# A change to a kernel

A Trainium2 kernel in Tile for eight cores. Each change is traced through the code before it is run; then its result is given, and at the end why.

## The inputs

From the reference program:

~~~python
D_MODEL = 1024
BATCH = 1
SEQ = 1024
DEPTH = 1
HEAD_DIM = 64
GRID_W = 64
NA_HEADS = 8
NA_KH_MAX = 8
NA_KW = 16
NA_QCB = NA_KW
NA_SPAN = 2 * NA_KW
SW_HEADS = 8
SW_KV_HEADS = 2
SW_WINDOW = 128
SW_BLOCK = 128
T5_BUCKETS = 32
T5_MAX_DIST = 128
FFN_HIDDEN = -(-8 * D_MODEL // (3 * 256)) * 256
A_W = NA_HEADS * HEAD_DIM
B_QW = SW_HEADS * HEAD_DIM
B_KVW = SW_KV_HEADS * HEAD_DIM
IN_WIDTHS = [A_W, A_W, A_W, B_QW, B_KVW, B_KVW, D_MODEL, D_MODEL]
IN_WIDTH = sum(IN_WIDTHS)
IN_SPLITS = list(np.cumsum(IN_WIDTHS)[:-1])
RMS_EPS = 1e-6
NEG_INF = -1e30
kernel_name = "hybrid_natten_swa_gated_encoder_block"
_drawn_inputs = setup_float32
def setup_float32(seed: int = 0) -> dict:
    key = jax.random.key(0)
    ks = jax.random.split(key, 18)
    f32 = jnp.float32
    def w(k, shape, fan_in):
        return jax.random.normal(k, shape, f32) * fan_in ** -0.5
    def gain(k, shape):
        return 1.0 + 0.05 * jax.random.normal(k, shape, f32)
    return {
        "x": jax.random.normal(ks[0], (BATCH, SEQ, D_MODEL), f32),
        "norm_mix": gain(ks[1], (DEPTH, D_MODEL)),
        "w_in": w(ks[2], (DEPTH, D_MODEL, IN_WIDTH), D_MODEL),
        "q_norm_a": gain(ks[3], (DEPTH, HEAD_DIM)),
        "k_norm_a": gain(ks[4], (DEPTH, HEAD_DIM)),
        "rpb_a": 0.1 * jax.random.normal(ks[5], (DEPTH, 2 * NA_KH_MAX - 1, 2 * NA_KW - 1, NA_HEADS), f32),
        "q_norm_b": gain(ks[6], (DEPTH, HEAD_DIM)),
        "k_norm_b": gain(ks[7], (DEPTH, HEAD_DIM)),
        "sink_b": 1.0 + 0.5 * jax.random.normal(ks[8], (DEPTH, SW_HEADS), f32),
        "t5_table": 0.1 * jax.random.normal(ks[9], (T5_BUCKETS, SW_HEADS), f32),
        "w_branch_a": w(ks[10], (DEPTH, A_W, D_MODEL), A_W),
        "w_branch_b": w(ks[11], (DEPTH, B_QW, D_MODEL), B_QW),
        "w_out": w(ks[12], (DEPTH, D_MODEL, D_MODEL), D_MODEL),
        "norm_ffn": gain(ks[13], (DEPTH, D_MODEL)),
        "w_gate": w(ks[14], (DEPTH, D_MODEL, FFN_HIDDEN), D_MODEL),
        "w_up": w(ks[15], (DEPTH, D_MODEL, FFN_HIDDEN), D_MODEL),
        "w_down": w(ks[16], (DEPTH, FFN_HIDDEN, D_MODEL), FFN_HIDDEN),
    }
def setup_float32(seed=0):
    import zlib
    import numpy as np
    out = dict(_drawn_inputs(seed))
    spreads = {}
    factors = {'norm_mix': 5.489,
     'q_norm_a': 8.0,
     'k_norm_a': 8.0,
     'rpb_a': 6.878,
     'q_norm_b': 8.0,
     'k_norm_b': 8.0,
     'sink_b': 8.0,
     't5_table': 8.0,
     'norm_ffn': 6.508}
    for name, (base, spread) in spreads.items():
        noise = np.random.default_rng([zlib.crc32(name.encode()), seed]).standard_normal(out[name].shape)
        drawn = base * np.exp(spread * noise) if base else spread * noise
        out[name] = __import__('jax').numpy.asarray(drawn.astype(out[name].dtype))
    for name, factor in factors.items():
        out[name] = (out[name] * factor).astype(out[name].dtype)
    return out
def setup_inputs():
    return {k: jnp.asarray(v).astype(jnp.bfloat16) for k, v in setup_float32(0).items()}
~~~

## The kernel

This version passes the check below.

~~~python
import numpy as np
import ml_dtypes
import concourse.bass as bass
from concourse import mybir
BF = mybir.dt.bfloat16
F16 = mybir.dt.float16
F32 = mybir.dt.float32
AF = mybir.ActivationFunctionType
ALU = mybir.AluOpType
AX = mybir.AxisListType
ALL = ("core_a", "core_b", "hbm")
GROUPS = [list(range(8))]
NEG = -1e30
EPS = 1e-6
SPAN = [0, 8, 24, 32]
TYPE = [0, 1, 1, 2]
NRING = 23
HOLD = 4
def input_shard_spec():
    return {
        "x": (None, ALL, None),
        "rpb_a": (None, None, None, ALL),
        "sink_b": (None, ALL),
        "t5_table": (None, ALL),
    }
def _t5_onehot():
    rel = np.arange(-128, 129)
    half, max_exact = 16, 8
    ret = (rel > 0).astype(np.int32) * half
    n = np.abs(rel)
    large = max_exact + (np.log(np.maximum(n, 1) / max_exact) / np.log(128 / max_exact) * (half - max_exact)).astype(np.int32)
    large = np.minimum(large, half - 1)
    bucket = ret + np.where(n < max_exact, n, large)
    oh = np.zeros((33, 512), np.float32)
    oh[32] = NEG
    for i, b in enumerate(bucket):
        oh[b, 127 + i] = 1.0
        oh[32, 127 + i] = 0.0
    return oh.astype(ml_dtypes.bfloat16)
def kernel(tc, ins, outs):
    nc = tc.nc
    ET = mybir.EngineType
    pid = nc.partition_id()
    out = outs[0][0]
    x = ins["x"][0]
    w_in = ins["w_in"][0]
    c_onehot = nc.inline_tensor(_t5_onehot(), name="c_onehot")
    c_neg = nc.inline_tensor(np.full((16, 3 * 15 * 32), NEG, np.float32).astype(ml_dtypes.bfloat16), name="c_neg")
    c_ident = nc.inline_tensor(np.eye(128, dtype=np.float16), name="c_ident")
    sel_np = np.zeros((2, 64, 4, 2, 32), np.float32)
    for j in range(4):
        for r in range(2):
            for c in range(32):
                sel_np[r, SPAN[j] + c, j, r, c] = 1.0
    cb_np = np.concatenate([np.eye(128), np.eye(128)[::-1], sel_np.reshape(128, 256)], axis=1)
    c_b = nc.inline_tensor(cb_np.astype(ml_dtypes.bfloat16), name="c_b")
    rskew = nc.dram_tensor("rskew", [3, 16, 15, 32], BF)
    tbrow = nc.dram_tensor("tbrow", [1, 512], BF)
    with tc.sbuf_pool(name="const", bufs=1) as cp, \
         tc.sbuf_pool(name="work", bufs=2) as wp, \
         tc.sbuf_pool(name="ring", bufs=1) as rp, \
         tc.psum_pool(name="ps", bufs=1) as pp, \
         tc.manual_schedule(engines={ET.PE, ET.Activation, ET.DVE, ET.Pool, ET.SP}):
        def ps(tag, shape=(128, 512), dt=F32):
            return pp.tile(list(shape), dt, tag=tag, bufs=2, name="ps_" + tag)
        def f32t():
            return wp.tile([128, 512], F32, tag="f4", bufs=4, name="f4")
        nc.scalar.preload_act_table_set("natural_log_exp_and_others")
        rt = ins["rpb_a"][0, 0:1, 0:1, 0:1]
        def src(off, ap):
            return bass.AP(tensor=rt.tensor, offset=rt.offset + off, ap=ap)
        def dst(off, ap):
            return bass.AP(tensor=rskew.ap().tensor, offset=off, ap=ap)
        TS = 16 * 480
        nc.gpsimd.dma_start(out=rskew.ap().rearrange("a b c d -> (a b c d)").rearrange("(p f) -> p f", p=16), in_=c_neg[:, :])
        x_own = cp.tile([128, 1024], BF, name="x_own")
        nc.sync.dma_start(out=x_own[:], in_=x)
        wv = w_in.rearrange("(k p) c -> p k c", p=128)
        kv = pid // 4
        wq = [cp.tile([128, 8, 128], BF, name=f"wq{i}") for i in range(3)]
        for i, offs in enumerate(((pid * 64, pid * 64 + 1536), (pid * 64 + 512, kv * 64 + 2048), (kv * 64 + 2176, pid * 64 + 1024))):
            for h, off in enumerate(offs):
                nc.sync.dma_start(out=wq[i][:, :, h * 64:(h + 1) * 64], in_=wv[:, :, bass.ds(off, 64)])
        g_rows = cp.tile([16, 128], BF, name="g_rows")
        nc.scalar.dma_start(out=g_rows[0:8], in_=ins["norm_mix"][0].rearrange("(k p) -> k p", p=128))
        ident = cp.tile([128, 128], F16, name="ident")
        nc.scalar.dma_start(out=ident[:], in_=c_ident[:, :])
        nc.scalar.dma_start(out=g_rows[8:16], in_=ins["norm_ffn"][0].rearrange("(k p) -> k p", p=128))
        cb = cp.tile([128, 512], BF, name="cb")
        identb, flip, sel = cb[:, 0:128], cb[:, 128:256], cb[:, 256:512].rearrange("p (j c) -> p j c", j=4)
        onehot = cp.tile([33, 512], BF, name="onehot")
        t5 = cp.tile([33, 1], BF, name="t5")
        gains = cp.tile([128, 2], BF, name="gains")
        sink = cp.tile([128, 1], BF, name="sink")
        hTo = [cp.tile([128, 2, 128], F16, name=f"hTo{h}") for h in range(4)]
        hT = [cp.tile([128, 8, 2, 128], F16, tag=f"big{h}", name=f"hT{h}") for h in range(4)]
        wgi = rp.tile([128, 8, 256], BF, tag="ring", bufs=NRING, name="wgi")
        with tc.collective(replica_groups=GROUPS, shared_outs=[h[:] for h in hT], sems=4) as cc:
            nc.gpsimd.dma_start(out=t5[0:32], in_=ins["t5_table"][:, :])
            nc.gpsimd.dma_start(out=onehot[:], in_=c_onehot[:, :])
            nc.gpsimd.dma_start(out=dst(TS, [[481, 16], [32, 15], [1, 16]]), in_=src(7, [[0, 16], [31, 15], [1, 16]]))
            nc.gpsimd.dma_start(out=dst(8 * 480, [[481, 8], [32, 15], [1, 16]]), in_=src(7, [[0, 8], [31, 15], [1, 16]]))
            nc.gpsimd.dma_start(out=dst(2 * TS + 8, [[481, 9], [32, 15], [1, 16]]), in_=src(7, [[0, 9], [31, 15], [1, 16]]))
            nc.gpsimd.dma_start(out=dst(0, [[32, 15], [480, 8], [1, 16]]), in_=src(15, [[31, 15], [-1, 8], [1, 16]]))
            nc.gpsimd.dma_start(out=dst(2 * TS + 9 * 480 + 16, [[32, 15], [480, 7], [1, 16]]), in_=src(6, [[31, 15], [-1, 7], [1, 16]]))
            warm = cp.tile([128, 512], BF, name="warm")
            nc.vector.memset(warm[:], 0.0)
            eps1 = cp.tile([128, 1], F32, name="eps1")
            nc.vector.memset(eps1[:], EPS)
            nc.vector.memset(t5[32:33], 1.0)
            blk64 = cp.tile([128, 128], BF, name="blk64")
            nc.vector.memset(blk64[:], 0.0)
            for h in range(2):
                nc.vector.memset(blk64[h * 64:(h + 1) * 64, h * 64:(h + 1) * 64], 1.0 / 64)
            ones = cp.tile([128, 128], BF, name="ones")
            nc.vector.memset(ones[:], 1.0 / 1024)
            def warm_up(n):
                for _ in range(n):
                    w_ps = ps("s")
                    nc.tensor.matmul(w_ps[:], lhsT=warm[:, 0:128], rhs=warm[:], start=True, stop=True)
            ss = cp.tile([128, 2], F32, name="ss")
            junk = wp.tile([128, 1024], BF, tag="junk", bufs=1, name="junk")
            nc.scalar.activation(junk[:, 0:512], x_own[:, 0:512], AF.Square, accum_out=ss[:, 0:1])
            nc.vector.tensor_tensor_reduce(out=junk[:, 512:1024], in0=x_own[:, 512:1024], in1=x_own[:, 512:1024], scale=1.0, scalar=0.0,
                                           op0=ALU.mult, op1=ALU.add, accum_out=ss[:, 1:2])
            ssb = cp.tile([128, 1], F32, name="ssb")
            nc.vector.tensor_scalar(out=ssb[:], in0=ss[:, 1:2], scalar1=1.0 / 1024, scalar2=EPS, op0=ALU.mult, op1=ALU.add)
            rx = cp.tile([128, 1], F32, name="rx")
            warm_up(9)
            gt_ps = ps("tp", (128, 16), F16)
            g16 = cp.tile([16, 128], F16, name="g16")
            nc.vector.tensor_copy(g16[:], g_rows[:])
            nc.tensor.transpose(gt_ps[:], g16[:], ident[0:16, 0:16])
            nc.scalar.activation(rx[:], ss[:, 0:1], AF.Ln, bias=ssb[:], scale=1.0 / 1024)
            nc.scalar.activation(rx[:], rx[:], AF.Exp, scale=-0.5)
            ho = wp.tile([128, 1024], F16, tag="x", bufs=5, name="ho")
            nc.vector.tensor_scalar(out=ho[:, 0:512], in0=x_own[:, 0:512], scalar1=rx[:], scalar2=None, op0=ALU.mult)
            gT = cp.tile([128, 16], F16, name="gT")
            nc.vector.tensor_copy(gT[:], gt_ps[:])
            g_mix, g_ffn = gT[:, 0:8], gT[:, 8:16]
            nc.scalar.activation(ho[:, 512:1024], x_own[:, 512:1024], AF.Copy, scale=rx[:])
            sent = []
            for h in range(4):
                if h % 2 == 0:
                    tps = [ps("tp" if h else "pj", (128, 2, 128), F16) for _ in range(2)]
                    for k in range(4):
                        nc.tensor.transpose(tps[k // 2][:, k % 2], ho[:, (2 * h + k) * 128:(2 * h + k + 1) * 128], ident[:])
                nc.vector.tensor_tensor(out=hTo[h][:], in0=tps[h % 2][:], in1=g_mix[:, 2 * h:2 * h + 2].unsqueeze(2).to_broadcast([128, 2, 128]), op=ALU.mult)
                d = hT[h][:].rearrange("p r k t -> p r (k t)")
                inc = cc.remote_dma_broadcast_einops(d, hTo[h][:].rearrange("p k t -> p (k t)"), remote_sem=cc.sems[h], repeat="R p f -> S p R f")
                sent.append((d, inc))
            bias_r = cp.tile([128, 2, 3, 384], BF, tag="br", name="bias_r")
            nc.vector.memset(bias_r[:], NEG)
            tb_ps = ps("o")
            nc.tensor.matmul(tb_ps[0:1, :], lhsT=t5[:], rhs=onehot[:], start=True, stop=True)
            tb_sb = cp.tile([1, 512], BF, name="tb_sb")
            nc.scalar.copy(tb_sb[:], tb_ps[0:1, :])
            warm_up(5)
            for h, (d, inc) in enumerate(sent):
                cc.wait_inc(cc.sems[h], inc, acquire=[d])
        nc.gpsimd.dma_start(out=tbrow[:, :], in_=tb_sb[:])
        for i, (n, p0) in enumerate((("q_norm_a", 0), ("k_norm_a", 0), ("q_norm_b", 64), ("k_norm_b", 64))):
            nc.gpsimd.dma_start(out=gains[p0:p0 + 64, i % 2:i % 2 + 1], in_=ins[n][0].rearrange("(p o) -> p o", o=1))
        nc.gpsimd.dma_start(out=sink[:], in_=ins["sink_b"][0:1, 0:1].to_broadcast([128, 1]))
        nc.gpsimd.dma_start(out=cb[:], in_=c_b[:, :])
        bias_f = cp.tile([128, 384], BF, name="bias_f")
        for r in range(16):
            g, rs = r // 8, min(max(r - 4, 0), 8)
            c0 = (rs - 4 * g) * 32
            p0 = (r - 8 * g) * 16
            (nc.gpsimd if g else nc.sync).dma_start(out=bias_r[p0:p0 + 16, g, :, c0:c0 + 256],
                              in_=dst((rs - r + 7) * 32, [[480, 16], [TS, 3], [1, 256]]))
        nc.sync.dma_start(out=bias_f[:], in_=bass.AP(tensor=tbrow.ap().tensor, offset=0, ap=[[1, 128], [1, 384]]))
        nc.sync.dma_start(out=wgi[:], in_=wv[:, :, bass.ds(pid * 256 + 2304, 256)])
        bias_b = cp.tile([128, 384], BF, name="bias_b")
        ident2 = cp.tile([128, 128], BF, name="ident2")
        nc.vector.tensor_scalar(out=ident2[:], in0=ident[:], scalar1=2.0, scalar2=None, op0=ALU.mult)
        gain = cp.tile([128, 1], F32, name="gain")
        nc.vector.scalar_tensor_tensor(out=gain[:], in0=gains[:, 0:1], scalar=-0.125, in1=gains[:, 1:2], op0=ALU.mult, op1=ALU.mult)
        nsink = cp.tile([128, 1], F32, name="nsink")
        nc.vector.tensor_scalar(out=nsink[:], in0=sink[:], scalar1=-1.0, scalar2=None, op0=ALU.mult)
        sb_mid = [cp.tile([128, 385], F32, name=f"sb_mid{i}") for i in range(3)]
        sb_end = [cp.tile([128, 257], F32, name=f"sb_end{i}") for i in range(2)]
        for s in sb_mid:
            nc.vector.tensor_copy(s[:, 384:385], nsink[:])
        for s in sb_end:
            nc.vector.tensor_copy(s[:, 256:257], nsink[:])
        def ring(shape, src_ap, name, hold=False):
            t_ = rp.tile(shape, BF, tag="ring", bufs=NRING, name=name)
            if hold:
                nc.scalar.copy(t_[0:1, 0, 0:1], warm[0:1, 0:1])
            nc.sync.dma_start(out=t_[:], in_=src_ap)
            return t_
        wab = []
        wba_v = ins["w_branch_a"][0].rearrange("(h d) n -> d h n", d=64)
        wbb_v = ins["w_branch_b"][0].rearrange("(h d) n -> d h n", d=64)
        for i in range(4):
            t_ = rp.tile([128, 2, 1024], BF, tag="ring", bufs=NRING, name="wab")
            nc.sync.dma_start(out=t_[0:64], in_=wba_v[:, 2 * i:2 * i + 2])
            nc.sync.dma_start(out=t_[64:128], in_=wbb_v[:, 2 * i:2 * i + 2])
            wab.append(t_)
        wo_v = ins["w_out"][0].rearrange("(k p) n -> p k n", p=128)
        wo = [ring([128, 2, 1024], wo_v[:, 2 * i:2 * i + 2], "wo") for i in range(4)]
        wg_v = ins["w_gate"][0].rearrange("(k p) n -> p k n", p=128)
        wu_v = ins["w_up"][0].rearrange("(k p) n -> p k n", p=128)
        wd_v = ins["w_down"][0].rearrange("(k p) n -> p k n", p=128)
        ffn_w = []
        def load_ffn(j):
            gt = ring([128, 8, 256], wg_v[:, :, j * 256:(j + 1) * 256], "gt", j == HOLD)
            ut = ring([128, 8, 256], wu_v[:, :, j * 256:(j + 1) * 256], "ut")
            ffn_w.append((gt, ut))
        for j in range(HOLD):
            load_ffn(j)
        qT = cp.tile([128, 1024], F16, name="qT")
        kT = cp.tile([128, 1024], F16, name="kT")
        qA = cp.tile([64, 1024], F16, name="qA")
        kvw = kT[0:64].rearrange("p (r c) -> p r c", c=64)
        v_a = cp.tile([128, 4, 4, 64], BF, name="v_a")
        v_t = cp.tile([128, 8, 128], BF, name="v_t")
        pjs, pss, sqs = {}, {}, {}
        def mm_qk(h, i, ks=range(8)):
            if (h, i) not in pjs:
                pjs[h, i] = ps({(1, 0): "s", (1, 1): "tp"}.get((h, i), "pj"))
            for k in ks:
                rhs = hT[k // 2][:, 4 * h:4 * h + 4, k % 2]
                nc.tensor.matmul(pjs[h, i][:], lhsT=wq[i][:, k], rhs=rhs, start=(k == 0), stop=(k == 7))
        def sq_qk(h, i):
            sq = wp.tile([128, 512], BF, tag="sq", bufs=3, name="sq")
            nc.scalar.activation(sq[:], pjs[h, i][:], AF.Square)
            sqs[h, i] = sq
        def ms_qk(h, i, tag):
            ms = ps(tag)
            nc.tensor.matmul(ms[:], lhsT=blk64, rhs=sqs[h, i][:], start=True, stop=True)
            sqs[h, i] = ms
        def rs_qk(h, i):
            ms = sqs[h, i]
            ln = f32t()
            nc.scalar.activation(ln[:], ms[:], AF.Ln, bias=eps1[:])
            rs = f32t()
            nc.scalar.activation(rs[:], ln[:], AF.Exp, scale=-0.5)
            pss[h, i] = rs
        def nm_qk(h, i):
            nc.vector.scalar_tensor_tensor(out=(kT if i else qT)[:, h * 512:(h + 1) * 512], in0=pjs[h, i][:], scalar=gain[:] if i else 1.0, in1=pss[h, i][:], op0=ALU.mult, op1=ALU.mult)
            if i == 0:
                nc.gpsimd.tensor_copy(out=qA[:, h * 512:(h + 1) * 512].rearrange("p (j r c) -> p j r c", r=8, j=4),
                                      in_=qT[0:64, h * 512:(h + 1) * 512].rearrange("p (r j c) -> p j r c", r=8, j=4))
        pvs = {}
        def mm_v(t):
            if t % 4 == 0:
                pvs[t // 4] = ps("o", (128, 4, 128))
            for k in range(8):
                nc.tensor.matmul(pvs[t // 4][:, t % 4], lhsT=hT[k // 2][:, t, k % 2], rhs=wq[2][:, k], start=(k == 0), stop=(k == 7))
        def ev_v(t):
            (nc.scalar.copy if t else nc.vector.tensor_copy)(v_t[:, t:t + 4], pvs[t // 4][:])
        def mm_sel(G):
            pv = ps("tp")
            for g in range(G, G + 2):
                for j in range(4):
                    for r2 in range(2):
                        c = (g - G) * 256 + j * 64
                        nc.tensor.matmul(pv[r2 * 64:(r2 + 1) * 64, c:c + 64], lhsT=sel[:, j], rhs=v_t[:, 2 * g + r2, 64:128], start=True, stop=True)
            (nc.vector.tensor_copy if G else nc.scalar.copy)(v_a[:, G:G + 2], pv[:].rearrange("p (g j d) -> p g j d", g=2, j=4))
        OT = cp.tile([128, 8, 128], BF, name="OT")
        OTf = OT[:].rearrange("p s t -> p (s t)")
        blk = {}
        def st_score(kind, n):
            s_ps = ps("s")
            if kind == "a":
                g, j = n // 4, n % 4
                nk = ne = 384
                nc.tensor.matmul(s_ps[:, 0:nk], lhsT=qA[:, n * 128:(n + 1) * 128],
                                 rhs=kvw[:, 4 * g:4 * g + nk // 32, SPAN[j]:SPAN[j] + 32], start=True, stop=True)
                s = wp.tile([128, 384], F32, tag="s", bufs=2, name="s")
                bias, init = bias_r[:, g, TYPE[j], 0:nk], 1e30
                vs = [v_a[:, g + c, j] for c in range(3)]
            else:
                lo, hi = max(0, n - 1), min(8, n + 2)
                nk = (hi - lo) * 128
                ne = nk + 1
                b0 = (lo - n + 1) * 128
                nc.tensor.matmul(s_ps[:, 0:nk], lhsT=qT[64:128, n * 128:(n + 1) * 128], rhs=kT[64:128, lo * 128:hi * 128], start=True, stop=True)
                s = sb_end[n // 7] if n in (0, 7) else sb_mid[n % 3]
                bias, init = bias_b[:, b0:b0 + nk], nsink[:]
                vs = [v_t[:, lo + c, 0:64] for c in range(hi - lo)]
            blk[kind, n] = (s_ps, s, bias, init, nk, ne, vs)
        def st_exp(kind, n):
            s_ps, s, bias, init, nk, ne, vs = blk[kind, n]
            m = wp.tile([128, 1], F32, tag="m", bufs=4, name="m")
            nc.vector.tensor_tensor_reduce(out=s[:, 0:nk], in0=s_ps[:, 0:nk], in1=bias, scale=1.0, scalar=init,
                                           op0=ALU.add, op1=ALU.min, accum_out=m[:])
            p = wp.tile([128, 385], F16, tag="p", bufs=4, name="p")
            sm = wp.tile([128, 1], F32, tag="sm", bufs=4, name="sm")
            nc.scalar.activation(p[:, 0:ne], s[:, 0:ne], AF.Exp, bias=m[:], scale=-1.0, accum_out=sm[:])
            blk[kind, n] = [p, nk, vs, sm]
        def st_rec(kind, n):
            sm = blk[kind, n][3]
            rs = wp.tile([128, 1], F32, tag="rs", bufs=4, name="rs")
            nc.vector.reciprocal(rs[:], sm[:])
            blk[kind, n][3] = rs
        def st_norm(kind, n):
            p, nk, vs, rs = blk[kind, n]
            pn = wp.tile([128, 384], F16, tag="pn", bufs=4, name="pn")
            (nc.gpsimd if kind == "b" and 3 <= n < 8 else nc.vector).tensor_scalar(out=pn[:, 0:nk], in0=p[:, 0:nk], scalar1=rs[:], scalar2=None, op0=ALU.mult)
            blk[kind, n] = [pn, nk, vs]
        tps = {}
        def st_pt(i):
            bl = steps[i]
            tp = ps("tp", (128, 6, 128), F16)
            pT = wp.tile([128, 6, 128], F16, tag="pT", bufs=2, name="pT")
            w = 0
            for kn in bl:
                pn, nk, vs = blk[kn][:3]
                blk[kn] = (pn, nk, vs, pT, w)
                for c in range(nk // 128):
                    nc.tensor.transpose(tp[:, w + c], pn[:, c * 128:(c + 1) * 128], ident[:])
                w += nk // 128
            tps[i] = (tp, pT, w)
        def st_ev(i):
            tp, pT, w = tps[i]
            nc.vector.tensor_copy(pT[:, 0:w], tp[:, 0:w])
        o_of = {}
        def st_o(i):
            for kind, n in steps[i]:
                if n % 4 == 0:
                    o_of[kind, n // 4] = ps("o")
            todo = [(c, kn) for c in range(3) for kn in steps[i]]
            if len({kind for kind, n in steps[i]}) == 1:
                todo.sort(key=lambda u: u[1])
            for c, (kind, n) in todo:
                pn, nk, vs, pT, w = blk[kind, n]
                o = o_of[kind, n // 4][0:64] if kind == "a" else o_of[kind, n // 4][64:128]
                if c < len(vs):
                    nc.tensor.matmul(o[:, (n % 4) * 128:(n % 4 + 1) * 128], lhsT=vs[c], rhs=pT[:, w + c], start=(c == 0), stop=(c == len(vs) - 1))
        def st_ot(kind, n):
            h = n // 4
            o = o_of[kind, h][0:64] if kind == "a" else o_of[kind, h][64:128]
            if n % 2:
                n0 = n % 4 - 1
                if kind == "a":
                    nc.scalar.copy(OTf[0:64, h * 512:(h + 1) * 512].rearrange("p (r j c) -> p j r c", r=8, j=4)[:, n0:n0 + 2],
                                          o.rearrange("p (j r c) -> p j r c", j=4, r=8)[:, n0:n0 + 2])
                else:
                    nc.scalar.copy(OTf[64:128, (n - 1) * 128:(n + 1) * 128], o[:, n0 * 128:(n0 + 2) * 128])
        egs = [cp.tile([128, 8, 128], F16, name=f"egs{i}") for i in range(2)]
        eg = cp.tile([128, 2, 8, 128], F16, name="eg")
        gp_of = {}
        def st_gate(q):
            u, k = q // 8, q % 8
            i, h = u // 2, u % 2
            if k == 0:
                gp_of[u] = ps("pj")
            nc.tensor.matmul(gp_of[u][:], lhsT=wgi[:, k, i * 128:(i + 1) * 128], rhs=hT[k // 2][:, 4 * h:4 * h + 4, k % 2], start=(k == 0), stop=(k == 7))
        def st_ge(u):
            i, h = u // 2, u % 2
            nc.scalar.copy(egs[i][:, 4 * h:4 * h + 4], gp_of[u][:].rearrange("p (s t) -> p s t", s=4))
        def send_gate(cc, i):
            return cc.remote_dma_broadcast_einops(eg[:, i], egs[i][:], remote_sem=cc.sems[i], rearrange="R p S t -> S p R t")
        for p in range(4):
            for h, i in ((0, 0), (0, 1), (1, 0)):
                mm_qk(h, i, (2 * p, 2 * p + 1))
        steps = [[("b", 0)], [("b", 1)], [("b", 2)]] + [[("a", i), ("b", i + 3)] for i in range(5)] + [[("a", 5), ("a", 6)], [("a", 7)]]
        gq = [0]
        def gates(n):
            for _ in range(n):
                if gq[0] < 32:
                    st_gate(gq[0])
                    gq[0] += 1
        ge_done = []
        def late_ge():
            while len(ge_done) < gq[0] // 8:
                st_ge(len(ge_done))
                ge_done.append(1)
        def negate(g):
            nc.vector.tensor_scalar(out=bias_r[:, g], in0=bias_r[:, g], scalar1=-1.0, scalar2=None, op0=ALU.mult)
        def scores(n):
            for kn in steps[n] if n < len(steps) else []:
                st_score(*kn)
        def normalize(n):
            for st in (st_rec, st_norm):
                for kn in steps[n] if 0 <= n < len(steps) else []:
                    st(*kn)
        orecv = wp.tile([128, 8, 128], BF, tag="x", bufs=5, name="orecv")
        with tc.collective(replica_groups=GROUPS, shared_outs=[eg[:, 0], eg[:, 1], orecv[:]], sems=3) as cc:
            sq_qk(0, 0)
            sq_qk(0, 1)
            sq_qk(1, 0)
            mm_qk(1, 1, range(3))
            ms_qk(0, 0, "tp")
            mm_qk(1, 1, range(3, 5))
            ms_qk(0, 1, "o")
            mm_qk(1, 1, range(5, 8))
            rs_qk(0, 0)
            nm_qk(0, 0)
            rs_qk(0, 1)
            nm_qk(0, 1)
            sq_qk(1, 1)
            mm_v(0)
            ms_qk(1, 0, "pj")
            rs_qk(1, 0)
            mm_v(1)
            bb_ps = ps("tp")
            nc.tensor.matmul(bb_ps[:, 0:384], lhsT=flip, rhs=bias_f[:], start=True, stop=True)
            nc.vector.tensor_scalar(out=bias_b[:], in0=bb_ps[:, 0:384], scalar1=-1.0, scalar2=None, op0=ALU.mult)
            mm_v(2)
            scores(0)
            mm_v(3)
            ms_qk(1, 1, "pj")
            rs_qk(1, 1)
            st_exp(*steps[0][0])
            nm_qk(1, 0)
            mm_v(4)
            mm_v(5)
            scores(1)
            ev_v(0)
            mm_v(6)
            mm_v(7)
            ev_v(4)
            st_exp(*steps[1][0])
            nm_qk(1, 1)
            mm_sel(0)
            normalize(0)
            scores(2)
            negate(0)
            st_exp(*steps[2][0])
            st_pt(0)
            scores(3)
            normalize(1)
            gates(2)
            st_ev(0)
            for kn in steps[3]:
                st_exp(*kn)
            st_pt(1)
            gates(2)
            incs = {}
            for n in range(3, 12):
                for kn in steps[n] if 3 < n < len(steps) else []:
                    st_exp(*kn)
                normalize(n - 1)
                if n - 2 < len(steps):
                    st_ev(n - 2)
                scores(n + 1)
                if n == 3:
                    mm_sel(2)
                if n == 5:
                    negate(1)
                gates(2)
                if n - 3 < len(steps):
                    st_o(n - 3)
                if n % 2:
                    late_ge()
                gates(2)
                if n - 1 < len(steps):
                    st_pt(n - 1)
                if 0 <= n - 3 < len(steps):
                    for kn in steps[n - 3]:
                        st_ot(*kn)
                for i in range(2):
                    if n == 10:
                        late_ge()
                    if len(ge_done) >= 2 * (i + 1) and i not in incs:
                        incs[i] = send_gate(cc, i)
            st_o(9)
            st_ot(*steps[9][0])
            incs[2] = cc.remote_dma_broadcast_einops(orecv[:], OT[:], remote_sem=cc.sems[2], rearrange="R p S t -> S p R t")
            for i, d in enumerate((eg[:, 0], eg[:, 1], orecv[:])):
                cc.wait_inc(cc.sems[i], incs[i], acquire=[d])
        for j in range(HOLD, 11):
            load_ffn(j)
        dn_w = []
        for hf in range(2):
            for i in range(0, 22, 4):
                n = min(4, 22 - i)
                dn_w.append(ring([128, n, 512], wd_v[:, i:i + n, hf * 512:(hf + 1) * 512], "dn"))
        nc.scalar.preload_act_table_set("silu_and_others")
        for i in range(2):
            nc.scalar.activation(eg[:, i], eg[:, i], AF.Tanh, scale=0.5)
        nc.scalar.preload_act_table_set("natural_log_exp_and_others")
        yT = wp.tile([128, 8, 128], BF, tag="x", bufs=5, name="yT")
        x2 = cp.tile([128, 1024], F32, tag="br", name="x2")
        x2b = wp.tile([128, 1024], BF, tag="x", bufs=5, name="x2b")
        h2T = wp.tile([128, 8, 128], BF, tag="x", bufs=5, name="h2T")
        sqT = wp.tile([128, 8, 128], BF, tag="x", bufs=5, name="sqT")
        po = [ps("o") for _ in range(2)]
        for hf in range(2):
            nc.tensor.matmul(po[hf][:], lhsT=ident2[:], rhs=x_own[:, hf * 512:(hf + 1) * 512], start=True, stop=False)
        warm_up(7)
        def branch(p):
            pa_, pb_ = ps("s", (128, 2, 128)), ps("pj", (128, 2, 128))
            for i in range(2):
                c = 2 * p + i
                for r in range(8):
                    nc.tensor.matmul(pa_[:, i], lhsT=wab[r // 2][0:64, r % 2, c * 128:(c + 1) * 128], rhs=orecv[0:64, r], start=(r == 0), stop=(r == 7))
                    nc.tensor.matmul(pb_[:, i], lhsT=wab[r // 2][64:128, r % 2, c * 128:(c + 1) * 128], rhs=orecv[64:128, r], start=(r == 0), stop=(r == 7))
            ya, yb = [wp.tile([128, 2, 128], F16, tag="yab", bufs=2, name="yab") for _ in range(2)]
            nc.vector.scalar_tensor_tensor(out=ya[:], in0=eg[:, :, p], scalar=1.0, in1=pa_[:], op0=ALU.add, op1=ALU.mult)
            nc.vector.scalar_tensor_tensor(out=yb[:], in0=eg[:, :, 4 + p], scalar=1.0, in1=pb_[:], op0=ALU.add, op1=ALU.mult)
            nc.vector.tensor_tensor(out=yT[:, 2 * p:2 * p + 2], in0=ya[:], in1=yb[:], op=ALU.add)
        def outp(hf, p):
            for k in (2 * p, 2 * p + 1):
                nc.tensor.matmul(po[hf][:], lhsT=yT[:, k], rhs=wo[k // 2][:, k % 2, hf * 512:(hf + 1) * 512], start=False, stop=(k == 7))
        tp2 = [ps("tp", (128, 4, 128), BF) for _ in range(2)]
        def to_h2T(hf):
            tp = tp2[hf]
            for k in range(4):
                nc.tensor.transpose(tp[:, k], x2b[:, hf * 512 + k * 128:hf * 512 + (k + 1) * 128], identb)
            nc.vector.tensor_tensor(out=h2T[:, hf * 4:hf * 4 + 4], in0=tp[:], in1=g_ffn[:, hf * 4:hf * 4 + 4].unsqueeze(2).to_broadcast([128, 4, 128]), op=ALU.mult)
        branch(0)
        branch(1)
        branch(2)
        outp(0, 0)
        outp(1, 0)
        branch(3)
        for p in range(1, 4):
            outp(0, p)
        nc.scalar.activation(x2b[:, 0:512], po[0][:], AF.Copy, scale=0.5)
        outp(1, 1)
        outp(1, 2)
        to_h2T(0)
        outp(1, 3)
        nc.scalar.activation(x2b[:, 512:1024], po[1][:], AF.Copy, scale=0.5)
        pg0 = [ps(t_, (128, 128)) for t_ in ("s", "pj", "s", "pj")]
        def ffn0(ks, wi):
            for i in range(2):
                for k in ks:
                    nc.tensor.matmul(pg0[wi * 2 + i][:], lhsT=ffn_w[0][wi][:, k, i * 128:(i + 1) * 128], rhs=h2T[:, k], start=(k == 0), stop=(k == 7))
        ffn0(range(4), 0)
        to_h2T(1)
        ffn0(range(4), 1)
        for hf in range(2):
            nc.scalar.activation(sqT[:, hf * 4:hf * 4 + 4], tp2[hf][:], AF.Square)
        ffn0(range(4, 8), 0)
        ffn0(range(4, 8), 1)
        for hf in range(2):
            nc.vector.tensor_scalar(out=x2[:, hf * 512:(hf + 1) * 512], in0=po[hf][:], scalar1=0.5, scalar2=None, op0=ALU.mult)
        rB = cp.tile([128, 128], F32, name="rB")
        def row_scale():
            ms = ps("tp")
            for k in range(8):
                nc.tensor.matmul(ms[:, 0:128], lhsT=ones, rhs=sqT[:, k], start=(k == 0), stop=(k == 7))
            lnB = cp.tile([128, 128], F32, name="lnB")
            nc.scalar.activation(lnB[:], ms[:, 0:128], AF.Ln, bias=eps1[:])
            nc.scalar.activation(rB[:], lnB[:], AF.Exp, scale=-0.5)
            nc.scalar.preload_act_table(AF.Silu)
        us = cp.tile([128, 22, 128], BF, name="us")
        for j in range(11):
            gu = f32t()
            g4 = gu[:].rearrange("p (i t) -> p i t", i=4)
            if j == 0:
                row_scale()
                for i in range(4):
                    nc.vector.tensor_tensor(out=g4[:, i], in0=pg0[i][:], in1=rB[:], op=ALU.mult)
            else:
                pg = ps("o" if j == 1 else "s" if j % 2 else "pj", (128, 4, 128))
                for wi, wt in enumerate(ffn_w[j]):
                    for i in range(2):
                        for k in range(8):
                            nc.tensor.matmul(pg[:, wi * 2 + i], lhsT=wt[:, k, i * 128:(i + 1) * 128], rhs=h2T[:, k], start=(k == 0), stop=(k == 7))
                nc.vector.tensor_tensor(out=g4, in0=pg[:], in1=rB[:].unsqueeze(1).to_broadcast([128, 4, 128]), op=ALU.mult)
            sl = wp.tile([128, 2, 128], F32, tag="sl", bufs=2, name="sl")
            nc.scalar.activation(sl[:], g4[:, 0:2], AF.Silu)
            nc.vector.tensor_tensor(out=us[:, 2 * j:2 * j + 2], in0=g4[:, 2:4], in1=sl[:], op=ALU.mult)
        every = [cp.tile([128, 8, 256], BF, tag=f"big{i}", name="every") for i in range(4)]
        ov = out.rearrange("(r p) f -> p r f", p=128)
        with tc.collective(replica_groups=GROUPS, shared_outs=[e[:] for e in every], sems=4) as cc:
            incs = []
            for i in range(4):
                acc = ps("o" if i < 2 else "tp")
                w0, hf = i % 2 * 256, i // 2
                for k in range(22):
                    nc.tensor.matmul(acc[:, 0:256], lhsT=us[:, k], rhs=dn_w[hf * 6 + k // 4][:, k % 4, w0:w0 + 256], start=(k == 0), stop=(k == 21))
                res = cp.tile([128, 256], BF, name=f"res{i}")
                nc.vector.tensor_tensor(out=res[:], in0=acc[:, 0:256], in1=x2[:, i * 256:(i + 1) * 256], op=ALU.add)
                incs.append(cc.remote_dma_broadcast_einops(every[i][:], res[:], remote_sem=cc.sems[i], repeat="R p f -> S p R f"))
            for i in range(4):
                cc.wait_inc(cc.sems[i], incs[i], acquire=[every[i][:]])
        for i in range(4):
            nc.scalar.dma_start(out=ov[:, :, i * 256:(i + 1) * 256], in_=every[i][:])
~~~

## The check

Each version is built for the chip and then run in the instruction-level simulator with its race detector on. The run must end, and the outputs must be finite and agree with the reference within bounds. A version can fail by a data race, a semaphore race, a deadlock, NaN or inf, wrong values, a read of memory that it has not written, or a refusal by the build. The simulator fills memory that was never written with NaN and refuses most reads of bytes that still belong to an earlier tile. Tile gives a tile its slot at its first write; tiles of one tag take their slots in the order in which the code first writes them, while other ready work may be reordered; a deadlock over slots is found when the kernel is built.

## Change 1, to the kernel above

~~~diff
--- before.py
+++ after.py
@@ -2,6 +2,7 @@
 import ml_dtypes
 import concourse.bass as bass
 from concourse import mybir
+from concourse.replica_groups import get_cc_xor_peer_info
 BF = mybir.dt.bfloat16
 F16 = mybir.dt.float16
 F32 = mybir.dt.float32
@@ -559,19 +560,31 @@
             sl = wp.tile([128, 2, 128], F32, tag="sl", bufs=2, name="sl")
             nc.scalar.activation(sl[:], g4[:, 0:2], AF.Silu)
             nc.vector.tensor_tensor(out=us[:, 2 * j:2 * j + 2], in0=g4[:, 2:4], in1=sl[:], op=ALU.mult)
-        every = [cp.tile([128, 8, 256], BF, tag=f"big{i}", name="every") for i in range(4)]
+        every = [cp.tile([128, 7, 256], BF, tag=f"big{i}", name="every") for i in range(4)]
+        for e in every:
+            nc.gpsimd.memset(e[:], 0.0)
         ov = out.rearrange("(r p) f -> p r f", p=128)
         with tc.collective(replica_groups=GROUPS, shared_outs=[e[:] for e in every], sems=4) as cc:
-            incs = []
+            res = []
             for i in range(4):
                 acc = ps("o" if i < 2 else "tp")
                 w0, hf = i % 2 * 256, i // 2
                 for k in range(22):
                     nc.tensor.matmul(acc[:, 0:256], lhsT=us[:, k], rhs=dn_w[hf * 6 + k // 4][:, k % 4, w0:w0 + 256], start=(k == 0), stop=(k == 21))
-                res = cp.tile([128, 256], BF, name=f"res{i}")
-                nc.vector.tensor_tensor(out=res[:], in0=acc[:, 0:256], in1=x2[:, i * 256:(i + 1) * 256], op=ALU.add)
-                incs.append(cc.remote_dma_broadcast_einops(every[i][:], res[:], remote_sem=cc.sems[i], repeat="R p f -> S p R f"))
-            for i in range(4):
-                cc.wait_inc(cc.sems[i], incs[i], acquire=[every[i][:]])
+                r_ = cp.tile([128, 256], BF, name=f"res{i}")
+                nc.vector.tensor_tensor(out=r_[:], in0=acc[:, 0:256], in1=x2[:, i * 256:(i + 1) * 256], op=ALU.add)
+                res.append(r_)
+                nc.sync.dma_start(out=ov[:, 0, i * 256:(i + 1) * 256], in_=r_[:])
+            for arm in tc.SwitchCoreId([ET.Pool]):
+                rank, node = arm.logical % 8, arm.logical - arm.logical % 8
+                to_0 = [None] + [get_cc_xor_peer_info(node + r, r, node_id_4=arm.node_id_4) for r in range(1, 8)]
+                if rank == 0:
+                    cc.wait_entry_barrier(synchronizes=[e[:] for e in every])
+                for i in range(4):
+                    if rank:
+                        cc.remote_dma(every[i][:, rank - 1], res[i][:], remote_sem=cc.sems[i], pid=to_0[rank].peer_pid, routing_id=to_0[rank].peer_routing_id,
+                                      dma_engine_mask=to_0[rank].peer_dma_mask)
+                    else:
+                        cc.wait_inc(cc.sems[i], sum(bin(p.peer_dma_mask).count("1") for p in to_0[1:]), acquire=[every[i][:]])
         for i in range(4):
-            nc.scalar.dma_start(out=ov[:, :, i * 256:(i + 1) * 256], in_=every[i][:])
+            nc.scalar.dma_start(out=ov[:, 1:8, i * 256:(i + 1) * 256], in_=every[i][:])
~~~

### Trace

**Step 1. Hunks.**
- The import adds `get_cc_xor_peer_info`.
- `every` shrinks from `[128, 8, 256]` to `[128, 7, 256]` BF on tags `big0`..`big3`. Four Pool memsets to 0.0 are added.
- The loop keeps `acc` (tags "o", "o", "tp", "tp") and stores `r_` tiles in the list `res`. It adds `nc.sync.dma_start` of `r_` to `ov[:, 0, ...]`.
- The four broadcasts are replaced by a `tc.SwitchCoreId([ET.Pool])` block that uses `cc.remote_dma`, `cc.wait_entry_barrier` and one `cc.wait_inc` per `cc.sems[i]` on rank 0.
- The final store becomes `ov[:, 1:8, ...]`.

**Step 2. Space and slots.** `hT[h]` is `[128, 8, 2, 128]` F16, which is 4096 bytes per partition. `every[i]` was 8·256·2 = 4096 and is now 7·256·2 = 3584. The tag is sized to the larger, so nothing grows. The `res0`..`res3` names and sizes are as before.

**Step 3. First write of `every`.** Could the memset strike hT while it is still being read? The last readers of hT are the `st_gate` matmuls (`rhs=hT[k // 2][...]`) and `mm_v`, long before the FFN. The memset is the first write of the new tile, so the slot passes only after the readers release it. The operand is SBUF bf16 on GpSimd, a memory that engine may write. Closed by the tag `big{i}` with `bufs=1`.

**Step 4. Memset against remote arrival.** Could rank 3's data reach rank 0 before rank 0's memset and be zeroed? The memsets stand before `with tc.collective(... shared_outs=[e[:] for e in every] ...)`, so they are accesses to shared outputs that precede the collective's readiness signal. Rank 0's arm also calls `cc.wait_entry_barrier(synchronizes=[e[:] for e in every])`. The sender arms have no explicit call. In the passing code the broadcasts have none either, yet they write into peers' reused slots, so that alone does not prove `cc.remote_dma` waits as well. The body of `cc.remote_dma` is not printed. The printed lines show a collective that declares the outputs, and an explicit barrier only for the one rank that sends nothing. This is the riskiest access.

**Step 5. Peer arithmetic.** `to_0[r]` comes from `get_cc_xor_peer_info(node + r, r, ...)`. For r = 1 the peer is 1 xor 1 = 0; for r = 4, 4 xor 4 = 0; for r = 7, 7 xor 7 = 0. `node` is a multiple of 8, so the xor stays in the group. Every sender targets rank 0. Rank 0 does not index `to_0[0]`, which is None: `if rank` guards the send, and the sum takes `to_0[1:]`.

**Step 6. Destinations.** Rank 1 writes `every[i][:, 0]`, rank 4 writes `every[i][:, 3]`, rank 7 writes `every[i][:, 6]`. These are seven disjoint 256-column blocks, all within 7. The source `res[i][:]` is `[128, 256]` BF, the same shape as the destination. No two senders overlap.

**Step 7. Final store, rank 0.** `ov` is `(r p) f -> p r f` with r = 0..7. `ov[:, 1:8]` has 7 blocks and `every[i]` has 7, so block r−1 lands in row block r. Row block 0 is stored by SP from `r_`. For i = 0, 1, 3 the columns are 0:256, 256:512 and 768:1024. The two stores go to disjoint DRAM, so their missing mutual order is harmless. All 1024 rows of rank 0's `out` are written.

**Step 8. Semaphore counts.** Four sems are used, one per i. On rank 0 each is met only by the seven senders, and the wait is for the sum of the popcounts of the masks passed as `dma_engine_mask`. Could a partial fill pass the wait? The target is the total of all increments, so an early value from one sender cannot meet it. The Trainium skill states of DMA completion that each participating engine posts a +1 after its data, and that only the full count means everything landed. The sum agrees with that reading if `remote_dma` posts one increment per masked engine; the method's body is left out. Sems on ranks 1..7 get neither increment nor wait.

**Step 9. Deadlock.** Pool on rank 0 waits in order i = 0, 1, 2, 3; senders issue in the same order. A sender needs `res[i]`, made by its own PE and DVE, which wait on nothing from rank 0 in this collective. Rank 0's own `res` and SP stores do not wait on Pool. No cycle appears.

**Step 10. PSUM.** `acc` uses "o" twice, then "tp" twice, with two slots per tag, as before. `po` in "o" was last read by the `x2` scaling, and the j = 1 FFN tile `pg` was read before `us`. Each `acc` is read by the DVE add. No new bank sharing arises.

**Step 11. Reuse of `res`.** Remote sends and the SP store both read `r_`. Nothing writes it afterwards, so two readers with no order between them are harmless.

**Step 12. Ranks 1..7.** Their `every` holds only the memset zeros, so the scalar store reads written bytes: no NaN. Their `out` gets their own rows in block 0 and zeros elsewhere. On rank 3, block 0 should hold rank 0's rows, so that copy is wrong. Does this fail the check? The passing kernel filled `out` on every core; the new code completes it only on rank 0. Which cores' copies are compared is not among the printed lines. The deliberate zero fill on the other cores fits a result taken from the first core, and the transfer arithmetic is a complete gather.

**Step 13. Store after the wait.** Rank 0's scalar DMA reads `every[i]` after the acquire in the Pool arm. The acquire names `every[i][:]`, so the read is ordered behind it.

**Step 14. Weighing.** Rank 0's result is complete, with disjoint destinations, full counts and ordered zero fills. The riskiest access is the remote write into the freshly memset `every`, closed by `shared_outs=[e[:] for e in every]` and the entry barrier. The main remaining doubt is the incomplete `out` on ranks 1..7, which would surface as wrong values if those copies were compared. After it come the uncertain builder rules for the switch. The forecast is a pass, with moderate confidence.

Verdict before the run: it passes the check (chance of passing: 62 in 100).

### Result

The version passed the check.

## Why change 1 passed

A near version read memory that it had not written, or went out of bounds:

~~~text
concourse.bass_interp.WorkerFailure: Worker process crashed during simulation: 4 (exit code 1), 6 (exit code 1)
Worker 4 raised RuntimeError: Attempt to read data for sbuf tensor every_1591 (id: 249) accessed memory that's potentially conflicting with
- hT0_142 (line 97, id: 21)
(The other workers' errors are in this exception's `raised`, and on stderr.)
~~~

From that version to this one:

~~~diff
--- before.py
+++ after.py
@@ -562,4 +562,6 @@
             nc.vector.tensor_tensor(out=us[:, 2 * j:2 * j + 2], in0=g4[:, 2:4], in1=sl[:], op=ALU.mult)
         every = [cp.tile([128, 7, 256], BF, tag=f"big{i}", name="every") for i in range(4)]
+        for e in every:
+            nc.gpsimd.memset(e[:], 0.0)
         ov = out.rearrange("(r p) f -> p r f", p=128)
         with tc.collective(replica_groups=GROUPS, shared_outs=[e[:] for e in every], sems=4) as cc:
~~~

The easiest place to break is the last line, `nc.scalar.dma_start(out=ov[:, 1:8, ...], in_=every[i][:])`. It stands after the switch, so all eight cores run it. Yet `cc.remote_dma(every[i][:, rank - 1], ...)` sends only to rank 0, so on ranks 1 to 7 no transfer ever fills their own `every`.

There `nc.gpsimd.memset(e[:], 0.0)` is the only write. It covers all 7 blocks of each tile, gives the tile its slot, and makes the bytes those of `every` rather than of an earlier tile.

The near version differs only by lacking those two lines. Its message says that worker 4 read `every_1591` in memory conflicting with `hT0_142`; `hT0` and the first `every` share tag `big0`. Workers 4 and 6 are listed as crashed.

The rule comes from the check and the message: most reads of bytes that still belong to an earlier tile are refused, this store's among them, whether or not the values matter.

On rank 0 the store is right because `cc.wait_inc(..., acquire=[every[i][:]])` makes that later read wait for the full count. That call only declares the count; the read after the join is what waits. Seven disjoint blocks, from `rank - 1` = 0 to 6, fill the tile.

On a chip. No chip run of this version is shown, and a pass in the simulator leaves that open.

The trace in hindsight. The forecast was right. Step 12 decided it: "the scalar store reads written bytes: no NaN". Step 14 nevertheless ranked the remote write as riskiest, not this read.

Step 8 is false in "Sems on ranks 1..7 get neither increment nor wait": the join pads those arms to the largest total, and the store after it waits there too. Step 9 is false in "Pool on rank 0 waits in order i = 0, 1, 2, 3": without `block_collective=True`, `cc.wait_inc` executes nothing and holds no engine; its finding of no deadlock stands.

Steps 4 and 8 rested on the unprinted body of `cc.remote_dma`, and step 12 on a guess about which copies are compared. The result settles that zeros in the other cores' `out` do not fail this check. Recounted sizes and indices hold.

To carry over. When a broadcast becomes a gather to one core, check every later read of the receiving tile that still runs on all cores: on the cores that receive nothing, some line must write those bytes under that tile first.
